# A change to a kernel

A Trainium2 kernel in Tile for eight cores. Each change is traced through the code before it is run; then its result is given, and at the end why.

## The reference

~~~python
import math
import jax, jax.numpy as jnp
from jax import lax
import numpy as np
D_MODEL = 1024
BATCH = 1
SEQ = 256
DEPTH = 2
N_MIXERS = 2
N_HEADS = 16
HEAD_DIM = D_MODEL // N_HEADS
D_ATTN = N_HEADS * HEAD_DIM
DILATED_GROUPS = ((128, 1), (512, 4), (2048, 16))
N_GROUPS = len(DILATED_GROUPS)
BLOCK = 128
D_FF = 7 * D_MODEL // 2
N_EXPERTS = 8
TOP_K = 2
RMS_EPS = 1e-6
kernel_name = 'hybrid_dilated_stickbreaking_moe'
def rmsnorm(x, g):
    xf = x.astype(jnp.float32)
    y = xf * lax.rsqrt(jnp.mean(xf * xf, axis=-1, keepdims=True) + RMS_EPS)
    return (y * g.astype(jnp.float32)).astype(x.dtype)
def alibi_slopes(n):
    return jnp.asarray(2.0 ** (-8.0 * np.arange(1, n + 1) / n), dtype=jnp.float32)
def dilated_window_branch(q, k, v, window, dilation, slopes):
    b, s, h, dh = q.shape
    span = window // dilation
    n_prev = -(-span // BLOCK)
    sub_len = s // dilation
    nb = -(-sub_len // BLOCK)
    sub_pad = nb * BLOCK
    def to_sub(t):
        t = t.reshape(b, sub_len, dilation, h, dh).transpose(0, 2, 1, 3, 4)
        t = jnp.pad(t, ((0, 0), (0, 0), (0, sub_pad - sub_len), (0, 0), (0, 0)))
        return t.reshape(b, dilation, nb, BLOCK, h, dh)
    def band(t):
        tp = jnp.pad(t, ((0, 0), (0, 0), (n_prev, 0), (0, 0), (0, 0), (0, 0)))
        return jnp.concatenate([tp[:, :, i:i + nb] for i in range(n_prev + 1)], axis=3)
    qb = to_sub(q)
    kband = band(to_sub(k))
    vband = band(to_sub(v)).astype(jnp.float32)
    nk = (n_prev + 1) * BLOCK
    a = jnp.arange(BLOCK)[:, None]
    m = jnp.arange(nk)[None, :]
    rel = n_prev * BLOCK + a - m
    kpos = (jnp.arange(nb) * BLOCK)[:, None, None] + (a - rel)[None]
    valid = ((rel >= 0) & (rel <= span))[None] & (kpos >= 0)
    bias = -slopes[:, None, None] * (rel * dilation).astype(jnp.float32)[None]
    scores = jnp.einsum('brnqhd,brnkhd->brnhqk', qb, kband,
                        preferred_element_type=jnp.float32) * (1.0 / math.sqrt(dh))
    scores = jnp.where(valid[None, None, :, None], scores + bias, -jnp.inf)
    s_max = jnp.max(scores, axis=-1, keepdims=True)
    p = jnp.exp(scores - s_max)
    z = jnp.sum(p, axis=-1)
    out = jnp.einsum('brnhqk,brnkhd->brnqhd', p, vband)
    z_q = z.transpose(0, 1, 2, 4, 3)
    out = out / z_q[..., None]
    lse = s_max[..., 0].transpose(0, 1, 2, 4, 3) + jnp.log(z_q)
    out = out.reshape(b, dilation, sub_pad, h, dh)[:, :, :sub_len]
    out = out.transpose(0, 2, 1, 3, 4).reshape(b, s, h, dh)
    lse = lse.reshape(b, dilation, sub_pad, h)[:, :, :sub_len]
    lse = lse.transpose(0, 2, 1, 3).reshape(b, s, h)
    return out, lse
def dilated_mixer(hn, w_in, w_out, slopes):
    b, s, _ = hn.shape
    proj = (hn @ w_in).reshape(b, s, N_GROUPS, 3, N_HEADS, HEAD_DIM)
    outs, lses = [], []
    for g, (window, dilation) in enumerate(DILATED_GROUPS):
        o, l = dilated_window_branch(proj[:, :, g, 0], proj[:, :, g, 1], proj[:, :, g, 2],
                                     window, dilation, slopes)
        outs.append(o)
        lses.append(l)
    wts = jax.nn.softmax(jnp.stack(lses, axis=0), axis=0)
    y = jnp.sum(wts[..., None] * jnp.stack(outs, axis=0), axis=0)
    return y.reshape(b, s, D_ATTN).astype(hn.dtype) @ w_out
def stick_breaking_mixer(hn, w_qkv, w_out):
    b, s, _ = hn.shape
    qkv = (hn @ w_qkv).reshape(b, s, 3, N_HEADS, HEAD_DIM)
    q, k, v = qkv[:, :, 0], qkv[:, :, 1], qkv[:, :, 2]
    scale = 1.0 / math.sqrt(HEAD_DIM)
    outs = []
    for blk in range(s // BLOCK):
        start = blk * BLOCK
        end = start + BLOCK
        z = jnp.einsum('bqhd,bkhd->bhqk', q[:, start:end], k[:, :end],
                       preferred_element_type=jnp.float32) * scale
        t_idx = start + jnp.arange(BLOCK)[:, None]
        s_idx = jnp.arange(end)[None, :]
        strict = s_idx < t_idx
        log_beta = jax.nn.log_sigmoid(z)
        log_1mb = jnp.where(strict, jax.nn.log_sigmoid(-z), 0.0)
        after = lax.cumsum(log_1mb, axis=3, reverse=True) - log_1mb
        att = jnp.where(strict, jnp.exp(log_beta + after), 0.0)
        outs.append(jnp.einsum('bhqk,bkhd->bqhd', att, v[:, :end].astype(jnp.float32)))
    y = jnp.concatenate(outs, axis=1)
    return y.reshape(b, s, D_ATTN).astype(hn.dtype) @ w_out
def swiglu(hn, w_gate_up, w_down):
    g, u = jnp.split(hn @ w_gate_up, 2, axis=-1)
    return (jax.nn.silu(g) * u) @ w_down
def moe_swiglu(hn, w_router, w_gate_up, w_down):
    logits = jnp.einsum('bsd,de->bse', hn, w_router, preferred_element_type=jnp.float32)
    top_val, top_idx = lax.top_k(logits, TOP_K)
    top_w = jax.nn.softmax(top_val, axis=-1)
    gates = jnp.sum(jax.nn.one_hot(top_idx, N_EXPERTS, dtype=jnp.float32) * top_w[..., None], axis=-2)
    y = jnp.zeros_like(hn)
    for e in range(N_EXPERTS):
        y = y + gates[..., e:e + 1].astype(hn.dtype) * swiglu(hn, w_gate_up[e], w_down[e])
    return y
def setup_float32(seed: int = 0) -> dict:
    key = jax.random.key(0)
    ks = jax.random.split(key, 14)
    n_a = (DEPTH + 1) // 2
    n_b = DEPTH // 2
    def w(k, shape, fan_in):
        return jax.random.normal(k, shape, jnp.float32) * (fan_in ** -0.5)
    return {
        'x': jax.random.normal(ks[0], (BATCH, SEQ, D_MODEL), jnp.float32),
        'mix_norm': 1.0 + 0.02 * jax.random.normal(ks[1], (DEPTH, D_MODEL), jnp.float32),
        'ffn_norm': 1.0 + 0.02 * jax.random.normal(ks[2], (DEPTH, D_MODEL), jnp.float32),
        'dil_w_in': w(ks[3], (n_a, D_MODEL, N_GROUPS * 3 * D_ATTN), D_MODEL),
        'dil_w_out': w(ks[4], (n_a, D_ATTN, D_MODEL), D_ATTN),
        'sb_w_qkv': w(ks[5], (n_b, D_MODEL, 3 * D_ATTN), D_MODEL),
        'sb_w_out': w(ks[6], (n_b, D_ATTN, D_MODEL), D_ATTN),
        'ffn_w_gate_up': w(ks[7], (n_a, D_MODEL, 2 * D_FF), D_MODEL),
        'ffn_w_down': w(ks[8], (n_a, D_FF, D_MODEL), D_FF),
        'moe_w_router': w(ks[9], (n_b, D_MODEL, N_EXPERTS), D_MODEL),
        'moe_w_gate_up': w(ks[10], (n_b, N_EXPERTS, D_MODEL, 2 * D_FF), D_MODEL),
        'moe_w_down': w(ks[11], (n_b, N_EXPERTS, D_FF, D_MODEL), D_FF),
        'final_norm': 1.0 + 0.02 * jax.random.normal(ks[12], (D_MODEL,), jnp.float32),
    }
def reference_float32(x, mix_norm, ffn_norm, dil_w_in, dil_w_out, sb_w_qkv, sb_w_out,
              ffn_w_gate_up, ffn_w_down, moe_w_router, moe_w_gate_up, moe_w_down, final_norm):
    slopes = alibi_slopes(N_HEADS)
    h = x
    for i in range(DEPTH):
        j = i // 2
        hn = rmsnorm(h, mix_norm[i])
        if i % N_MIXERS == 0:
            h = h + dilated_mixer(hn, dil_w_in[j], dil_w_out[j], slopes)
        else:
            h = h + stick_breaking_mixer(hn, sb_w_qkv[j], sb_w_out[j])
        hn = rmsnorm(h, ffn_norm[i])
        if i % 2 == 0:
            h = h + swiglu(hn, ffn_w_gate_up[j], ffn_w_down[j])
        else:
            h = h + moe_swiglu(hn, moe_w_router[j], moe_w_gate_up[j], moe_w_down[j])
    return rmsnorm(h, final_norm)
_drawn_inputs = setup_float32
def setup_float32(seed=0):
    import zlib
    import numpy as np
    out = dict(_drawn_inputs(seed))
    spreads = {}
    factors = {}
    for name, (base, spread) in spreads.items():
        noise = np.random.default_rng([zlib.crc32(name.encode()), seed]).standard_normal(out[name].shape)
        drawn = base * np.exp(spread * noise) if base else spread * noise
        out[name] = __import__('jax').numpy.asarray(drawn.astype(out[name].dtype))
    for name, factor in factors.items():
        out[name] = (out[name] * factor).astype(out[name].dtype)
    return out
def setup_inputs():
    return {k: jnp.asarray(v).astype(jnp.bfloat16) for k, v in setup_float32(0).items()}
def reference(**inputs):
    out = reference_float32(**{k: v.astype(jnp.float32) for k, v in inputs.items()})
    return jax.tree.map(lambda v: v.astype(jnp.bfloat16), out)
~~~

## The kernel

This version passes the check below. Parts that the changes do not touch are left out, as marked.

~~~python
import numpy as np
import ml_dtypes
from concourse import mybir
import concourse.bass as bass
BF = mybir.dt.bfloat16
F32 = mybir.dt.float32
I32 = mybir.dt.int32
AF = mybir.ActivationFunctionType
OP = mybir.AluOpType
AX = mybir.AxisListType
ALL = [list(range(8))]
NEG = -1e30
EPS = 1e-6
def input_shard_spec():
    m = ("core_a", "core_b", "hbm")
    return {
        "moe_w_gate_up": (None, m, None, None),
        "moe_w_down": (None, m, None, None),
        "dil_w_out": (None, m, None),
        "sb_w_out": (None, m, None),
        "ffn_w_down": (None, m, None),
    }
def _consts():
    bf = ml_dtypes.bfloat16
    i = np.arange(128)
    ident = np.eye(128, dtype=np.float32)
    sut = np.where(i[:, None] < i[None, :], 1.0, 0.0).astype(np.float32)
    cst = np.stack([ident, sut], 1).astype(bf)
    sl = 2.0 ** (-8.0 * np.arange(1, 17) / 16)
    ab = (sl[:, None] * np.arange(256)[None, :]).astype(np.float32)
    hi = ab.astype(bf)
    lo = (ab - hi.astype(np.float32)).astype(bf)
    al = np.stack([hi.reshape(8, 512), lo.reshape(8, 512)], 1).reshape(16, 512)
    onehot = np.zeros((8, 128, 8), np.float32)
    for e in range(8):
        onehot[e, :, e] = 1
    onehot = onehot.reshape(1024, 8)
    return cst, al, onehot
def kernel(tc, ins, outs):
    nc = tc.nc
    out = outs[0]
    V, S, T, G = nc.vector, nc.scalar, nc.tensor, nc.gpsimd
    ET = mybir.EngineType
    cst_np, al_np, oh_np = _consts()
    cst_d = nc.inline_tensor(cst_np)
    al_d = nc.inline_tensor(al_np)
    oh_d = nc.inline_tensor(oh_np)
    with tc.sbuf_pool(name="w", bufs=1) as W, tc.sbuf_pool(name="s", bufs=1) as P:
        x = ins["x"]
        class Region:
            def __init__(self, m, nm):
                self.t = W.tile([128, 4096], BF, name=f"{nm}{m}", tag=f"wg{m}")
                self.o = 0
            def cut(self, shape, dt=BF):
                n = int(np.prod(shape[1:])) * (2 if dt == F32 else 1)
                ap = self.t[0:shape[0], self.o:self.o + n]
                self.o += n
                assert self.o <= 4096
                if dt == F32:
                    ap = ap.bitcast(F32)
                if len(shape) == 3:
                    ap = ap.rearrange("p (a b) -> p a b", a=shape[1])
                if len(shape) == 4:
                    ap = ap.rearrange("p (a b c) -> p a b c", a=shape[1], b=shape[2])
                return ap
        Z7, Z8, Z9, Z10, Z11, Z12, Z13 = (Region(m, "z") for m in range(7, 14))
        xt = Z7.cut([128, 2, 1024])
# ... lines 68 to 72 left out
        prs = [Z9.cut([128, 3, 384]) for _ in range(2)]
        mb = Z9.cut([128, 2, 384])
        al = Z9.cut([128, 2, 256])
        yT = Z9.cut([128, 256])
        pts = [Z10.cut([128, 3, 384]) for _ in range(2)]
# ... lines 78 to 85 left out
        onesF = Z9.cut([128, 64], F32)
        zms = [Z12.cut([128, 384], F32) for _ in range(2)]
        zxs, sps, ats = ([Z12.cut([128, 384]) for _ in range(2)] for _ in range(3))
        hid = Z11.cut([112, 4, 256])
        fsg = [Z11.cut([112, 256], F32) for _ in range(4)]
        fur = [Z11.cut([112, 256], F32) for _ in range(2)]
        idt = P.tile([128, 2, 128], BF, name="idt")
        cst = P.tile([128, 5, 128], BF, name="cst")
        graw = P.tile([128, 128], BF, name="graw")
        graw2 = P.tile([128, 128], BF, name="graw2")
        oh = P.tile([128, 8], F32, name="oh")
        iota = P.tile([128, 256], BF, name="iota")
        wr16 = Z7.cut([8, 1024])
        wr = P.tile([128, 8, 8], F32, name="wr")
        qmat = P.tile([128, 2, 224], BF, name="qmat")
        rep = P.tile([128, 32], F32, name="rep")
        onef = P.tile([1, 128], F32, name="onef")
        two = P.tile([128, 128], BF, name="two")
        idb = P.tile([128, 2, 128], F32, name="idb")
        gtok = P.tile([128, 256], BF, name="gtok")
        htok = P.tile([128, 256], F32, name="htok")
        identF = idb[:, 0, :]
        slab0 = W.tile([128, 7, 1024], BF, name="slab0", tag="sl0")
        slab1 = W.tile([128, 2, 8, 448], BF, name="slab1", tag="sl1")
        slab2 = W.tile([128, 7, 1024], BF, name="slab2", tag="sl2")
        slab3 = W.tile([128, 7, 1024], BF, name="slab3", tag="sl3")
        def win(g, q):
            c = q * 3 + g
            sl = slab0[:, c, :] if c < 7 else slab2[:, c - 7, :]
            return sl.rearrange("p (k c) -> p k c", k=8)
        wo = slab2[:, 2, :]
        fd = slab2[0:112, 3:7, :]
        fgu = slab1
        def sqkv(q):
            return slab3[:, q, :].rearrange("p (k c) -> p k c", k=8)
        so = slab3[:, 3, :]
        V.memset(xo[:], 0.0)
        V.memset(graw[:], 0.0)
        V.memset(graw2[:], 0.0)
        V.memset(al, 0.0)
        SYNC = mybir.DependencyInfo(mybir.DependencyClass.Sync, mybir.DependencyReason.DATA)
        def dma(**kw):
            return tc.keep_in_program_order(nc.sync.dma_start(**kw))
        def act_set(name):
            tc.keep_in_program_order(S.preload_act_table_set(name))
        LNEXP, SILU = "natural_log_exp_and_others", "silu_and_others"
        def adma(**kw):
            return tc.keep_in_program_order(nc.scalar.dma_start(**kw))
        dma(out=xt[:, 0, :], in_=x[0, 0:128, :])
        dma(out=xt[:, 1, :], in_=x[0, 128:256, :])
        pid = nc.sync.partition_id()
        adma(out=idt[:], in_=cst_d[:, :, :])
        adma(out=graw[0:16, :], in_=ins["mix_norm"].rearrange("l (f p) -> (l f) p", p=128))
        act_set(LNEXP)
        w_in = ins["dil_w_in"]
        def load_win(g, q):
            dma(out=win(g, q), in_=w_in[0, :, bass.ds(pid * 128 + (g * 3072 + q * 1024), 128)].rearrange("(k p) c -> p k c", p=128))
        for g in range(3):
            for q in range(2):
                load_win(g, q)
                if g == 0 and q == 0:
                    dma(out=al[0:2], in_=al_d[bass.ds(pid * 2, 2), :].rearrange("p (h s) -> p h s", h=2))
            if g == 0:
                dma(out=graw2[0:16, :], in_=ins["ffn_norm"].rearrange("l (f p) -> (l f) p", p=128))
                dma(out=graw2[16:24, :], in_=ins["final_norm"].rearrange("(f p) -> f p", p=128))
                dma(out=xo[0:32, :], in_=x[0, bass.ds(pid * 32, 32), :])
        for g in range(3):
            load_win(g, 2)
        dma(out=wo, in_=ins["dil_w_out"][0, :, :])
        wgu = ins["ffn_w_gate_up"]
        for kh in range(2):
            for u in range(2):
# ... lines 158 to 161 left out
        def fd_half(kh):
            return (1.4, lambda: dma(out=fd[:, 2 * kh:2 * kh + 2, :],
                                     in_=ins["ffn_w_down"][0, kh * 224:(kh + 1) * 224, :].rearrange("(j p) f -> p j f", p=112)))
        def gt(q):
            return (0.05, lambda: dma(out=gtok[q * 32:(q + 1) * 32, :],
                                      in_=ins["final_norm"][q * 256:(q + 1) * 256].unsqueeze(0).to_broadcast([32, 256])))
        def sq_load(q):
            return (1.46, lambda: dma(
                out=sqkv(q), in_=wq[0, :, bass.ds(pid * 128 + q * 1024, 128)].rearrange("(k p) c -> p k c", p=128)))
        stream += [fd_half(0), (0.1, lambda: dma(out=oh[:], in_=oh_d[bass.ds(pid * 128, 128), :])), gt(0),
# ... lines 172 to 175 left out
        def ld_wg(m, u, kh):
            if m not in wg:
                wg[m] = W.tile([128, 2, 8, 256], BF, name=f"wg{m}", tag=f"wg{m}")
            return dma(out=wg[m][:, u, kh * 4:(kh + 1) * 4, :],
                       in_=mw[0, 0, kh * 512:(kh + 1) * 512, u * 3584 + m * 256:u * 3584 + (m + 1) * 256].rearrange("(k p) c -> p k c", p=128))
        for m in range(14):
# ... lines 182 to 185 left out
        def ld_wd(m, k0, kn):
            if m not in wd:
                wd[m] = W.tile([128, 28, 256], BF, name=f"wd{m}", tag=f"sl{m}")
            return dma(out=wd[m][:, k0:k0 + kn, :],
                       in_=md[0, 0, k0 * 128:(k0 + kn) * 128, m * 256:(m + 1) * 256].rearrange("(k p) c -> p k c", p=128))
        KF = 20
        KP = [[7, 7, 7, 7]] * 3 + [[7, 7, 6, 4, 2, 2]]
# ... lines 193 to 195 left out
                stream.append((0.2 * kn, lambda m=m, k0=k0, kn=kn: ld_wd(m, k0, kn)))
                k0 += kn
        def pump(us, after=None):
            first = True
            while stream and us > 0:
                t, th = stream.pop(0)
                d = th()
                if first and after is not None:
                    tc.add_manual_dep(d.ins, after.ins.name, SYNC)
                first = False
                us -= t
        pump(5.1)
        ntri, none_, mean, ones, maskT = (cst[:, j, :] for j in range(5))
        ident, sut = idt[:, 0, :], idt[:, 1, :]
        G.memset(ones, 1.0)
        G.memset(none_, -1.0)
        G.memset(mean, 1.0 / 1024)
        G.memset(two[:], 1.0)
        dif, *dmod = (zms[0][:, i * 128:(i + 1) * 128].bitcast(I32) for i in range(3))
        G.iota(dif, [[-1, 128]], base=128, channel_multiplier=1, allow_small_or_imprecise_dtypes=True)
        mbv = mb.rearrange("p o (g s) -> p o g s", g=3)
        for g, dil in ((1, 4), (2, 16)):
            V.tensor_scalar(out=dmod[g - 1], in0=dif, scalar1=dil - 1, scalar2=None, op0=OP.bitwise_and)
            V.tensor_scalar(out=mbv[:, 1, g, :], in0=dmod[g - 1], scalar1=0.0, scalar2=None, op0=OP.is_equal)
            V.scalar_tensor_tensor(out=mbv[:, 0, g, :], in0=dif, scalar=128.0, in1=mbv[:, 1, g, :], op0=OP.is_ge, op1=OP.mult)
        V.tensor_scalar(out=mbv[:, 0, 0, :], in0=dif, scalar1=128.0, scalar2=None, op0=OP.is_ge)
        V.tensor_scalar(out=mbv[:, 1, 0, :], in0=dif, scalar1=128.0, scalar2=None, op0=OP.is_le)
        V.tensor_scalar(out=mb, in0=mb, scalar1=1.0, scalar2=-NEG, op0=OP.subtract, op1=OP.mult)
        G.memset(onef[:], 1.0)
        G.memset(onesF, 1.0)
        G.iota(iota[:], [[1, 256]], base=0, channel_multiplier=0, allow_small_or_imprecise_dtypes=True)
        G.memset(qmat[:], 0.0)
        G.tensor_copy(identF, ident)
        G.tensor_scalar(out=ntri, in0=sut, scalar1=1.0, scalar2=None, op0=OP.subtract)
        G.tensor_scalar(out=maskT, in0=sut, scalar1=1.0, scalar2=-NEG, op0=OP.subtract, op1=OP.mult)
        hT = P.tile([128, 8, 32], F32, name="hT")
        gT = P.tile([128, 5, 8], F32, name="gT")
        ev = [P.tile([128, 8, 256], BF, name=f"ev{j}") for j in range(2)]
        rs = P.tile([128, 8, 256], BF, name="rs")
        part = P.tile([128, 8, 256], BF, name="part")
        hn16 = [P.tile([128, 256], BF, name=f"hn16_{j}") for j in range(2)]
        rown = [P.tile([1, 32], F32, name=f"rown{j}") for j in range(2)]
        rall = [P.tile([1, 8, 32], F32, name=f"rall{j}") for j in range(2)]
        xtok = P.tile([32, 1024], BF, name="xtok")
        xall = ev[0][:].rearrange("p (b r) f -> p b (r f)", b=2)
        gall = P.tile([128, 2, 9], F32, name="gall")
        yfin = P.tile([128, 256], BF, name="yfin")
        eps = P.tile([128, 1], F32, name="eps")
        G.memset(eps[:], EPS)
        sgs = [P.tile([128, 256], F32, name=f"msg{i}") for i in range(2)]
# ... lines 246 to 248 left out
        def rms_rstd(outt, ms):
            n = outt.shape[0]
            tmp = P.tile(list(outt.shape), F32, name="rtmp", tag="rtmp", bufs=2)
            last["ln"] = S.activation(tmp[:], ms, AF.Ln, bias=eps[0:n])
            last["rstd"] = S.activation(outt, tmp[:], AF.Exp, scale=-0.5)
        def owner_scale(ps, gi, out16):
            pv = ps.rearrange("p (f t) -> p f t", f=8)
            return V.tensor_tensor(out=out16.rearrange("p (f t) -> p f t", f=8), in0=pv,
                                   in1=gT[:, gi, :].unsqueeze(2).to_broadcast([128, 8, 32]), op=OP.mult)
        def owner_rstd(ps_pool, ps, rstd):
            pv = ps.rearrange("p (f t) -> p f t", f=8)
            sq = P.tile([128, 8, 32], BF, name="sqn", tag="sq")
            S.activation(sq[:], pv, AF.Square)
            ms = ps_pool.tile([128, 512], F32, name="msn", tag="mm")
            for f in range(8):
                T.matmul(ms[0:1, 0:32], mean[:, 0:1], sq[:, f, :], start=(f == 0), stop=(f == 7))
            V.tensor_copy(hT[:], pv)
            rms_rstd(rstd, ms[0:1, 0:32])
        def warm(pool, n, **kw):
            ps = pool.tile([128, 512], F32, name="warm", **kw)
            for _ in range(n):
                tc.keep_in_program_order(T.matmul(ps[:], ident, cst[:, 0:4, :].rearrange("p a b -> p (a b)"), start=True, stop=True))
        def evac(i, o, inn):
            return V.tensor_copy(o, inn) if i % 2 == 0 else S.copy(o, inn)
        def put_part(ps_pool, lhs, rhs, nk, part_t):
            evs = []
            for j in range(4):
                ps = ps_pool.tile([128, 512], F32, name="po", tag="zt", bufs=4)
                for ff in range(2):
                    f = 2 * j + ff
                    for k in range(nk):
                        T.matmul(ps[:, ff * 256:(ff + 1) * 256], lhs(k, f), rhs(k), start=(k == 0), stop=(k == nk - 1))
                dst = part_t.rearrange("p s (f t) -> p f s t", f=8)[:, 2 * j:2 * j + 2]
                evs.append(evac(j, dst, ps[:].rearrange("p (f s t) -> p f s t", f=2, s=8)))
            return evs
        ss = P.tile([128, 2], F32, name="ss")
        rs0 = P.tile([128, 2], F32, name="rs0")
        shared = [rs[:]] + [e[:] for e in ev] + [gall[:]] + [r[:] for r in rall]
        with tc.collective(replica_groups=ALL, shared_outs=shared, sems=17) as cc:
            sems = list(cc.sems)
            def exchange_sum(j, pool):
                inc = cc.remote_dma_broadcast_einops(rs[:], part[:], remote_sem=sems[j], rearrange="R p S f -> S p R f")
                cc.wait_inc(sems[j], inc, acquire=[rs[:]])
                ps = pool.tile([128, 512], F32, name="rsum", tag="mm")
                T.matmul(ps[:, 0:256], identF, hT[:].rearrange("p f t -> p (f t)"), start=True, stop=False)
                for r in range(8):
                    T.matmul(ps[:, 0:256], ident, rs[:, r, :], start=False, stop=(r == 7))
                return ps[:, 0:256]
            def all_gather(j, dst, src, pat, sizes=None):
                inc = cc.remote_dma_broadcast_einops(dst, src, remote_sem=sems[j], repeat=pat, sizes=sizes)
                cc.wait_inc(sems[j], inc, acquire=[dst])
            with tc.psum_pool(name="pa", bufs=1) as PA, tc.manual_schedule(engines={ET.PE, ET.DVE, ET.Activation}):
                sc = [PA.tile([128, 3, 512], F32, name="sc", tag="sc", bufs=2) for _ in range(2)]
                def masks(h):
                    s_ = sc[h]
                    for bank, (o, kb) in enumerate(((0, 0), (1, 0), (0, 1))):
                        T.matmul(s_[:, bank, 0:384], ident, mb[:, o, :], start=True, stop=False)
                    for bank, (o, kb) in enumerate(((0, 0), (1, 0), (0, 1))):
                        T.matmul(s_[:, bank, 0:384], two[:], al[:, h, kb * 128:(kb + 1) * 128].unsqueeze(1).to_broadcast([128, 3, 128]), start=False, stop=False)
                def scores(h, gs):
                    hs = slice(h * 64, h * 64 + 64)
                    for bank, (qb, kb) in enumerate(((0, 0), (1, 0), (1, 1))):
                        for g in gs:
                            T.matmul(sc[h][:, bank, g * 128:(g + 1) * 128], qf[hs, g, qb * 128:(qb + 1) * 128],
                                     kT[hs, g, kb * 128:(kb + 1) * 128], start=False, stop=(g == 2))
                for _ in range(7):
                    T.matmul(sc[0][:, 0, 0:384], none_, cst[:, 1:4, :].rearrange("p a b -> p (a b)"), start=True, stop=True)
                gps = PA.tile([128, 128], BF, name="gps", tag="mm", bufs=2)
                T.transpose(gps[:], graw[:], ident)
                V.tensor_copy(gT[:, 0:2, :], gps[:, 0:16].rearrange("p (a f) -> p a f", a=2))
                for b in range(2):
                    S.activation(junk[:], xt[:, b, :], AF.Square, scale=1.0 / 32, accum_out=ss[:, b:b + 1])
                for half in range(2):
                    tp = PA.tile([128, 4, 256], BF, name="tp", tag="mm", bufs=2)
                    for i in range(4):
                        f = half * 4 + i
                        for b in range(2):
                            T.transpose(tp[:, i, b * 128:(b + 1) * 128], xt[:, b, f * 128:(f + 1) * 128], ident)
                    for i in range(4):
                        f = half * 4 + i
                        if i == 3:
                            S.activation(hnT[:, f, :], tp[:, i, :], AF.Copy, scale=gT[:, 0, f:f + 1])
                        else:
                            V.tensor_scalar(out=hnT[:, f, :], in0=tp[:, i, :], scalar1=gT[:, 0, f:f + 1], scalar2=None, op0=OP.mult)
                rms_rstd(rs0[:], ss[:])
                masks(0)
                masks(1)
                rb = PA.tile([128, 256], F32, name="rb", tag="mm", bufs=2)
                one_ = Z7.cut([128, 128])
                G.memset(one_, 1.0)
                for b in range(2):
                    V.tensor_scalar(out=drow[:, b, :], in0=ident, scalar1=rs0[:, b:b + 1], scalar2=None, op0=OP.mult)
                    T.matmul(rb[:, b * 128:(b + 1) * 128], one_, drow[:, b, :], start=True, stop=True)
                S.copy(rrow0[:], rb[:])
                for g in range(3):
                    for q in range(2):
                        ps = PA.tile([128, 512], F32, name="qk", tag="mm", bufs=2)
                        for k in range(8):
                            T.matmul(ps[:, 0:256], win(g, q)[:, k, :], hnT[:, k, :], start=(k == 0), stop=(k == 7))
                        if q == 0:
                            V.scalar_tensor_tensor(out=qf[:, g, :], in0=ps[:, 0:256], scalar=0.125, in1=rrow0[:], op0=OP.mult, op1=OP.mult)
                        else:
                            V.tensor_tensor(out=kT[:, g, :], in0=ps[:, 0:256], in1=rrow0[:], op=OP.mult)
                    if g == 1:
                        gps = PA.tile([128, 128], BF, name="gps2", tag="mm", bufs=2)
                        T.transpose(gps[:], graw2[:], ident)
                        V.tensor_copy(gT[:, 2:5, :], gps[:, 0:24].rearrange("p (a f) -> p a f", a=3))
                        for half in range(2):
                            tp = PA.tile([128, 4, 128], BF, name="tpo", tag="mm", bufs=2)
                            for f in range(4):
                                T.transpose(tp[:, f, :], xo[:, (half * 4 + f) * 128:(half * 4 + f + 1) * 128], ident)
                            V.tensor_copy(hT[:, half * 4:half * 4 + 4, :], tp[:, :, 0:32])
                        for h in range(2):
# ... lines 362 to 364 left out
                vps = [PA.tile([128, 512], F32, name="vps", tag="mm", bufs=2) for _ in range(2)]
# ... lines 366 to 372 left out
                nmx, z, rz = ([[P.tile([128, 1], F32, name=f"{nm}{h}{j}") for j in range(2)] for h in range(2)] for nm in ("nmx", "z", "rz"))
                for j in range(2):
                    for h in range(2):
                        V.tensor_reduce(out=nmx[h][j][:], in_=sc[h][:, bks[j], 0:384], axis=AX.XY, op=OP.max, negate=True)
                        S.activation(prs[h][:, bks[j], :], sc[h][:, bks[j], 0:384], AF.Exp, bias=nmx[h][j][:], accum_out=z[h][j][:])
                def vout(b):
                    o, i = vt[:, b].rearrange("p g c -> p (g c)"), vps[b][:, 0:384]
                    if b == 0:
                        V.tensor_scalar(out=o, in0=i, scalar1=rs0[:, b:b + 1], scalar2=None, op0=OP.mult)
                    else:
                        S.activation(o, i, AF.Copy, scale=rs0[:, b:b + 1])
                def flip(h):
                    tp = PA.tile([128, 3, 1024], BF, name="ptp", tag="sc", bufs=2)
                    for g in range(3):
                        for bank in range(3):
                            T.transpose(tp[:, g, bank * 128:(bank + 1) * 128], prs[h][:, bank, g * 128:(g + 1) * 128], ident)
                    V.tensor_copy(pts[h][:, 0:2, :], tp[:, 0:2, 0:384])
                    S.copy(pts[h][:, 2, :], tp[:, 2, 0:384])
                def invz(h):
                    for j in range(2):
                        V.reciprocal(rz[h][j][:], z[h][j][:])
                    for j in range(2):
                        V.tensor_scalar(out=dgs[h][:, j, :], in0=identF, scalar1=rz[h][j][:], scalar2=None, op0=OP.mult)
# ... lines 396 to 401 left out
                rzp = PA.tile([128, 512], F32, name="rzp", tag="mm", bufs=2)
                yps = PA.tile([128, 512], F32, name="yps", tag="mm", bufs=2)
# ... lines 404 to 412 left out
            with tc.psum_pool(name="pb", bufs=3) as PB:
# ... lines 414 to 421 left out
                wps = PB.tile([128, 8, 8], BF, name="wps", tag="mm")
# ... lines 423 to 433 left out
                def spread(j):
                    ps = PB.tile([128, 512], F32, name="rrp", tag="zt", bufs=4)
                    T.matmul(ps[:, 0:256], onef[:], rall[j][:].rearrange("p r t -> p (r t)"), start=True, stop=True)
                    S.copy(rrs[j], ps[:, 0:256])
                    return rrs[j]
                rhs0 = ev[0][:].rearrange("p r (f t) -> p f r t", f=8)
                for j in range(4):
                    gu = PB.tile([112, 2, 256], F32, name="gu", tag="mm")
# ... lines 442 to 463 left out
                with tc.manual_schedule(engines={ET.PE, ET.DVE, ET.Activation}):
                    def proj(q, nm):
                        ps = PB.tile([128, 512], F32, name=nm, tag="mm")
                        for k in range(8):
                            T.matmul(ps[:, 0:256], sqkv(q)[:, k, :], rhs1[:, k], start=(k == 0), stop=(k == 7))
                        return ps[:, 0:256]
# ... lines 470 to 476 left out
                    def zmask(lst):
                        zt = PB.tile([128, 512], F32, name="zt", tag="zt", bufs=4)
                        T.matmul(zt[:, 0:128], ident, maskT, start=True, stop=False)
                        T.matmul(zt[:, 256:384], ident, maskT, start=False, stop=False)
                        lst.append(zt)
                    def zscore(zt, h, last_):
                        hs = slice(h * 64, h * 64 + 64)
                        T.matmul(zt[:, 0:128], kS[hs, 0:128], qS[hs, 0:128], start=False, stop=False)
                        T.matmul(zt[:, 128:256], kS[hs, 0:128], qS[hs, 128:256], start=False, stop=False)
                        T.matmul(zt[:, 256:384], kS[hs, 128:256], qS[hs, 128:256], start=False, stop=last_)
# ... lines 487 to 502 left out
                    vtp = PB.tile([128, 2, 128], BF, name="vtp", tag="mm")
# ... lines 504 to 512 left out
                    yps = PB.tile([128, 512], F32, name="yps2", tag="mm")
# ... lines 514 to 523 left out
                sq = P.tile([128, 8, 32], BF, name="sqr", tag="sq")
                S.activation(sq[:], pv, AF.Square)
                hg = P.tile([128, 8, 32], F32, name="hgr", tag="hg")
                V.tensor_tensor(out=hg[:], in0=pv, in1=gT[:, 3, :].unsqueeze(2).to_broadcast([128, 8, 32]), op=OP.mult)
                hg16 = P.tile([128, 8, 32], BF, name="hg16", tag="hg16")
                V.tensor_copy(hg16[:], hg[:])
                lg = PB.tile([128, 512], F32, name="lg", tag="mm")
# ... lines 531 to 534 left out
                lgs = P.tile([32, 9], F32, name="lgs")
                S.copy(lgs[:], lg[0:32, 0:9])
                all_gather(7, gall[:], lgs[:], "R (b t) e -> S (R t) b e", {"b": 2, "t": 16})
                for j in range(2):
                    tp = PB.tile([32, 512], BF, name="xtp", tag="mm")
# ... lines 540 to 546 left out
            with tc.psum_pool(name="pm", bufs=2) as PB:
                pps = PB.tile([128, 512], F32, name="pps", tag="mm")
                gus = [PB.tile([128, 2, 256], F32, name=f"mgu{i}", bufs=1) for i in range(4)]
                early = tc.manual_schedule(engines={ET.PE, ET.DVE, ET.Activation})
                early.__enter__()
                top = P.tile([128, 2, 8], F32, name="top")
                for b in range(2):
                    V.max(out=top[:, b, :], in_=gall[:, b, 0:8])
                ge8 = P.tile([128, 2, 8], F32, name="ge8")
                V.tensor_tensor(out=ge8[:], in0=gall[:, :, 0:8], in1=oh[:].unsqueeze(1).to_broadcast([128, 2, 8]), op=OP.mult)
                le = P.tile([128, 2], F32, name="le")
                V.tensor_reduce(out=le[:], in_=ge8[:], axis=AX.X, op=OP.add)
                sel16 = P.tile([128, 2], BF, name="sel16")
                V.tensor_tensor(out=sel16[:], in0=le[:], in1=top[:, :, 1], op=OP.is_ge)
                rst = P.tile([128, 2], F32, name="rst")
                rms_rstd(rst[:], gall[:, :, 8])
                sr = P.tile([128, 2], F32, name="sr")
                V.tensor_tensor(out=sr[:], in0=sel16[:], in1=rst[:], op=OP.mult)
                T.matmul(pps[:, 2:3], ones, sel16[:, 0:1], start=True, stop=False)
                T.matmul(pps[:, 2:3], ones, sel16[:, 1:2], start=False, stop=False)
                T.matmul(pps[:, 0:2], sut, sel16[:], start=False, stop=False)
                T.matmul(pps[:, 1:2], ones, sel16[:, 0:1], start=False, stop=True)
                hp = PB.tile([128, 2, 128], F32, name="hp", tag="zt", bufs=2)
                for f in range(8):
                    q = f // 2
                    T.matmul(hp[q * 32:(q + 1) * 32, f % 2, :], hT[:, f, :], identF, start=True, stop=True)
                S.copy(htok[:].rearrange("p (a b) -> p a b", a=2), hp[:])
                ci = P.tile([1, 4], I32, name="ci")
                V.tensor_scalar(out=ci[:, 0:1], in0=pps[0:1, 2:3], scalar1=1.0, scalar2=None, op0=OP.max)
                pos = P.tile([128, 2], F32, name="pos")
                V.tensor_copy(pos[:], pps[:, 0:2])
                C = 256
                Sel = P.tile([128, 2, C], BF, name="Sel")
                SelG = P.tile([128, 2, C], BF, name="SelG")
                for b in range(2):
                    V.tensor_scalar(out=Sel[:, b, :], in0=iota[:], scalar1=pos[:, b:b + 1], scalar2=sr[:, b:b + 1], op0=OP.is_equal, op1=OP.mult)
                td = P.tile([128, 2], F32, name="td")
                V.tensor_tensor(out=td[:], in0=top[:, :, 0], in1=top[:, :, 1], op=OP.subtract)
                V.tensor_tensor(out=td[:], in0=td[:], in1=rst[:], op=OP.mult)
                te = P.tile([128, 2], F32, name="te")
                S.activation(te[:], td[:], AF.Exp, scale=-1.0)
                for i in range(2):
                    V.memset(gus[i][:, 1, :], 0.0)
                act_set(SILU)
                engs = {ET.PE: T, ET.Activation: S, ET.DVE: V}
# ... lines 592 to 594 left out
                for en, eng in engs.items():
                    rN[en] = eng.shape_register(0)
                    eng.move_shape([rN[en]], [[(1, nN)]])
                def dyn(ap, en, r=None):
                    return ap.shape_from_register((r or rN)[en])
                xe = ev[1]
                rN2 = {}
# ... lines 602 to 604 left out
                for m in range(4):
                    ps = PB.tile([128, 2, 256], F32, name="xps", tag=("mm", "zt")[m % 2])
# ... lines 607 to 615 left out
                for i in range(2, 4):
                    V.memset(gus[i][:, 1, :], 0.0)
                big = P.tile([1, 1], F32, name="big")
                V.tensor_scalar(out=big[:], in0=pps[0:1, 2:3], scalar1=128.0, scalar2=None, op0=OP.is_gt)
                V.tensor_scalar(out=ci[:, 1:2], in0=big[:], scalar1=255.0, scalar2=1.0, op0=OP.mult, op1=OP.add)
                V.tensor_scalar(out=ci[:, 2:3], in0=big[:], scalar1=127.0, scalar2=1.0, op0=OP.mult, op1=OP.add)
                ta = P.tile([128, 2], F32, name="ta")
                V.tensor_scalar(out=ta[:], in0=te[:], scalar1=1.0, scalar2=None, op0=OP.add)
                tr = P.tile([128, 2], F32, name="tr")
                V.reciprocal(tr[:], ta[:])
                w2 = P.tile([128, 2], F32, name="w2")
                V.tensor_tensor(out=w2[:], in0=te[:], in1=tr[:], op=OP.mult)
                V.tensor_tensor(out=tr[:], in0=tr[:], in1=w2[:], op=OP.subtract)
                ge = P.tile([128, 2], F32, name="ge")
                V.tensor_tensor(out=ge[:], in0=le[:], in1=top[:, :, 0], op=OP.is_ge)
                V.tensor_tensor(out=ge[:], in0=ge[:], in1=tr[:], op=OP.mult)
                V.tensor_tensor(out=w2[:], in0=w2[:], in1=sel16[:], op=OP.mult)
                V.tensor_tensor(out=ge[:], in0=ge[:], in1=w2[:], op=OP.add)
                for b in range(2):
                    V.tensor_scalar(out=SelG[:, b, :], in0=iota[:], scalar1=pos[:, b:b + 1], scalar2=ge[:, b:b + 1], op0=OP.is_equal, op1=OP.mult)
                SelT = P.tile([128, 2, 256], BF, name="SelT")
                hd = [ev[0][:, j, :] for j in range(8)]
                for j in range(28):
# ... lines 639 to 648 left out
                    if j == 4:
                        for cb in range(2):
                            tp = PB.tile([128, 512], BF, name="stp", tag="zt", bufs=2)
                            for b in range(2):
                                T.transpose(tp[:, b * 128:(b + 1) * 128], SelG[:, b, cb * 128:(cb + 1) * 128], ident)
                            V.tensor_copy(SelT[:, cb, :], tp[:, 0:256])
                        nT = nc.values_load(ci[0:1, 1:2], engines=(ET.PE, ET.Activation), min_val=1, max_val=256, skip_runtime_bounds_check_because=why)
                        nF = nc.values_load(ci[0:1, 2:3], engines=(ET.PE, ET.Activation), min_val=1, max_val=128, skip_runtime_bounds_check_because=why)
# ... lines 657 to 662 left out
                    wt = wg[j // 2]
                    gu = gus[j % 4]
                    for u in range(2):
                        for k in range(8):
                            T.matmul(dyn(gu[:, u, :], ET.PE), wt[:, u, k, (j % 2) * 128:(j % 2 + 1) * 128], dyn(xe[:, k, :], ET.PE), start=(k == 0), stop=(k == 7))
                    sg = sgs[j % 2]
                    S.activation(dyn(sg[:], ET.Activation), dyn(gu[:, 0, :], ET.Activation), AF.Silu)
                    V.tensor_tensor(out=hd[j], in0=sg[:], in1=gu[:, 1, :], op=OP.mult)
                early.__exit__(None, None, None)
                ptok = part[:].rearrange("p (b r) f -> p b (r f)", b=2)
                rtok = rs[:].rearrange("p (b r) f -> p b (r f)", b=2)
                def down(m, *hooks):
                    ps = PB.tile([128, 2, 256], F32, name="yd", tag="mm")
                    k0 = 0
                    ks = KP[m] if m < 3 else KP[m][:3]
                    for c, kn in enumerate(ks):
                        if 1 <= c <= len(hooks):
                            hooks[c - 1]()
# ... lines 681 to 686 left out
                def turn(m, done=True):
                    tp = PB.tile([128, 2, 2, 128], F32, name="ytp", tag="zt", bufs=2)
                    for i in range(2):
                        T.matmul(tp[:, 0, i, :], yT8[:, 2 * m + i, 0:128], ident, start=(i == 0), stop=False)
                    for i in range(2):
                        T.matmul(dyn(tp[:, 1, i, :], ET.PE, rF), yT8[:, 2 * m + i, 128:256], dyn(ident, ET.PE, rF), start=False, stop=(done and i == 1))
                    if not done:
                        return tp[:].rearrange("p c i f -> p c (i f)")
                    y = ye[:, :, m * 256:(m + 1) * 256].rearrange("p c (i f) -> p c i f", i=2)
                    S.copy(y[:, 0], tp[:, 0])
                    S.activation(dyn(y[:, 1], ET.Activation, rF), dyn(tp[:, 1], ET.Activation, rF), AF.Copy)
                def scatter(m):
                    fs = slice(m * 256, m * 256 + 256)
                    for b in range(2):
                        ps = gus[b]
                        bs = slice(b * 128, b * 128 + 128)
                        T.matmul(ps[:, 0, :], SelT[:, 0, bs], ye[:, 0, fs], start=True, stop=False)
                        T.matmul(dyn(ps[:, 0, :], ET.PE, rT), SelT[:, 1, bs], dyn(ye[:, 1, fs], ET.PE, rT), start=False, stop=True)
                        evac(b, ptok[:, b, fs], ps[:, 0, :])
                def exchange(m):
                    fs = slice(m * 256, m * 256 + 256)
                    sem = sems[(3, 9, 12, 13)[m]]
                    inc = cc.remote_dma_broadcast_einops(rtok[:, :, fs], ptok[:, :, fs], remote_sem=sem,
                                                         rearrange="R (S t) b f -> S (R t) b f", sizes={"t": 16})
                    cc.wait_inc(sem, inc, acquire=[rtok[:, :, fs]])
                with tc.manual_schedule(engines={ET.PE}):
                    def send(m):
                        scatter(m)
                        exchange(m)
                    def third():
                        turn(2)
                        act_set(LNEXP)
                    down(0)
                    down(1, lambda: turn(0), lambda: send(0))
                    down(2, lambda: turn(1), lambda: send(1))
                    down(3, third, lambda: send(2))
                    tp = turn(3, False)
                    fs = slice(768, 1024)
                    k0 = KF
                    for kn in KP[3][3:]:
                        for _ in range(3):
                            T.matmul(gus[3][:, 1, :], ident, SelT[:, 0, :], start=True, stop=True)
                        for k in range(k0, k0 + kn):
                            T.matmul(tp[:, 0, :], hd[k][:, 0:128], wd[3][:, k, :], start=False, stop=False)
                        for k in range(k0, k0 + kn):
                            T.matmul(dyn(tp[:, 1, :], ET.PE, rT), hd[k][:, 128:256], dyn(wd[3][:, k, :], ET.PE, rT), start=False, stop=(k == 27))
                        k0 += kn
                    V.tensor_copy(ye[:, 0, fs], tp[:, 0, :])
                    S.activation(dyn(ye[:, 1, fs], ET.Activation, rT), dyn(tp[:, 1, :], ET.Activation, rT), AF.Copy)
                    send(3)
                    ps = PB.tile([128, 512], F32, name="fsum", tag="mm")
                    hfin = ps[:, 0:256]
                    T.matmul(hfin, identF, htok[:], start=True, stop=False)
                    for q in range(4):
                        for b in range(2):
                            T.matmul(hfin, qmat[:, b, 96 - 32 * q:224 - 32 * q], rtok[:, b, q * 256:(q + 1) * 256], start=False, stop=(q == 3 and b == 1))
                    sqf = P.tile([128, 256], BF, name="sqf", tag="sq")
                    ssf = P.tile([128, 1], F32, name="ssf")
                    S.activation(sqf[:], hfin, AF.Square, scale=1.0 / 32, accum_out=ssf[:])
                    ms = PB.tile([128, 512], F32, name="msf", tag="mm")
                    T.matmul(ms[:, 0:1], idb[:, 1, :], ssf[:], start=True, stop=True)
                rstf = P.tile([128, 1], F32, name="rstf")
                rms_rstd(rstf[:], ms[:, 0:1])
                V.scalar_tensor_tensor(out=yfin[:], in0=hfin, scalar=rstf[:], in1=gtok[:], op0=OP.mult, op1=OP.mult)
                yall = ev[1]
                for hf in range(4):
# ... lines 753 to 758 left out
~~~

## The check

Each version is built for the chip and then run in the instruction-level simulator with its race detector on. The run must end, and the outputs must be finite and agree with the reference within bounds. A version can fail by a data race, a semaphore race, a deadlock, NaN or inf, wrong values, a read of memory that it has not written, or a refusal by the build. The simulator fills memory that was never written with NaN and refuses most reads of bytes that still belong to an earlier tile. Tile gives a tile its slot at its first write; tiles of one tag take their slots in the order in which the code first writes them, while other ready work may be reordered; a deadlock over slots is found when the kernel is built.

## Change 1, to the kernel above

~~~diff
--- before.py
+++ after.py
@@ -122,7 +122,6 @@
         V.memset(xo[:], 0.0)
         V.memset(graw[:], 0.0)
         V.memset(graw2[:], 0.0)
-        V.memset(al, 0.0)
         SYNC = mybir.DependencyInfo(mybir.DependencyClass.Sync, mybir.DependencyReason.DATA)
         def dma(**kw):
             return tc.keep_in_program_order(nc.sync.dma_start(**kw))
@@ -211,16 +210,17 @@
         G.memset(none_, -1.0)
         G.memset(mean, 1.0 / 1024)
         G.memset(two[:], 1.0)
+        tc.keep_in_program_order(V.memset(al, 0.0))
         dif, *dmod = (zms[0][:, i * 128:(i + 1) * 128].bitcast(I32) for i in range(3))
         G.iota(dif, [[-1, 128]], base=128, channel_multiplier=1, allow_small_or_imprecise_dtypes=True)
         mbv = mb.rearrange("p o (g s) -> p o g s", g=3)
         for g, dil in ((1, 4), (2, 16)):
-            V.tensor_scalar(out=dmod[g - 1], in0=dif, scalar1=dil - 1, scalar2=None, op0=OP.bitwise_and)
-            V.tensor_scalar(out=mbv[:, 1, g, :], in0=dmod[g - 1], scalar1=0.0, scalar2=None, op0=OP.is_equal)
-            V.scalar_tensor_tensor(out=mbv[:, 0, g, :], in0=dif, scalar=128.0, in1=mbv[:, 1, g, :], op0=OP.is_ge, op1=OP.mult)
-        V.tensor_scalar(out=mbv[:, 0, 0, :], in0=dif, scalar1=128.0, scalar2=None, op0=OP.is_ge)
-        V.tensor_scalar(out=mbv[:, 1, 0, :], in0=dif, scalar1=128.0, scalar2=None, op0=OP.is_le)
-        V.tensor_scalar(out=mb, in0=mb, scalar1=1.0, scalar2=-NEG, op0=OP.subtract, op1=OP.mult)
+            tc.keep_in_program_order(V.tensor_scalar(out=dmod[g - 1], in0=dif, scalar1=dil - 1, scalar2=None, op0=OP.bitwise_and))
+            tc.keep_in_program_order(V.tensor_scalar(out=mbv[:, 1, g, :], in0=dmod[g - 1], scalar1=0.0, scalar2=None, op0=OP.is_equal))
+            tc.keep_in_program_order(V.scalar_tensor_tensor(out=mbv[:, 0, g, :], in0=dif, scalar=128.0, in1=mbv[:, 1, g, :], op0=OP.is_ge, op1=OP.mult))
+        tc.keep_in_program_order(V.tensor_scalar(out=mbv[:, 0, 0, :], in0=dif, scalar1=128.0, scalar2=None, op0=OP.is_ge))
+        tc.keep_in_program_order(V.tensor_scalar(out=mbv[:, 1, 0, :], in0=dif, scalar1=128.0, scalar2=None, op0=OP.is_le))
+        tc.keep_in_program_order(V.tensor_scalar(out=mb, in0=mb, scalar1=1.0, scalar2=-NEG, op0=OP.subtract, op1=OP.mult))
         G.memset(onef[:], 1.0)
         G.memset(onesF, 1.0)
         G.iota(iota[:], [[1, 256]], base=0, channel_multiplier=0, allow_small_or_imprecise_dtypes=True)
@@ -724,8 +724,7 @@
                     fs = slice(768, 1024)
                     k0 = KF
                     for kn in KP[3][3:]:
-                        for _ in range(3):
-                            T.matmul(gus[3][:, 1, :], ident, SelT[:, 0, :], start=True, stop=True)
+                        T.matmul(gus[3][:, 1, :], ident, SelT[:, 0, :], start=True, stop=True)
                         for k in range(k0, k0 + kn):
                             T.matmul(tp[:, 0, :], hd[k][:, 0:128], wd[3][:, k, :], start=False, stop=False)
                         for k in range(k0, k0 + kn):
~~~

### Trace

1. The diff, hunk by hunk.
 - Hunk 1 deletes `V.memset(al, 0.0)` from the group of memsets ahead of the first DMAs. Buffer: `al`, a `[128, 2, 256]` bf16 cut of `Z9`.
 - Hunk 2 adds `tc.keep_in_program_order(V.memset(al, 0.0))` after `G.memset(two[:], 1.0)`, and wraps nine VectorE instructions that build `mb` (three per trip of a two-trip loop, then three more). Buffers: `al`, `mb`, `dif`, `dmod`. Operands and shapes are unchanged.
 - Hunk 3 cuts the dummy matmuls into `gus[3][:, 1, :]` from three per chunk to one per chunk in the last down projection. It touches one PSUM bank and no semaphore written in the kernel.

2. Hunk 1: which instructions write `al`, and in what code order? Before the change there are two: `V.memset(al, 0.0)` on all 128 partitions, then, in the trip `g == 0 and q == 0`, `dma(out=al[0:2], in_=al_d[bass.ds(pid * 2, 2), :]...)`, which fills partitions 0 and 1 with the hi and lo parts of slope times position. After both, partitions 0 and 1 hold ALiBi data and partitions 2 to 127 hold zero.

3. After the change the code order is as follows.
 - The load loop, first trip: `load_win(0, 0)`, then the DMA into `al[0:2]`.
 - The remaining `load_win` calls, `wo`, the gate-up loads and the stream setup (partly left out), then `pump(5.1)`.
 - `G.memset(ones, 1.0)`, `none_`, `mean`, `two`.
 - `V.memset(al, 0.0)`.
 The memset now comes after the DMA, and its operand is the whole of `al`, not `al[2:]`. Partitions 0 and 1 are inside its range.

4. Are the two writes unordered, so that this is a race? Both go through tiles that the framework tracks, and they overlap on partitions 0 and 1 of the `Z9` region, a write after a write. Tile derives such dependencies from the order in which the code issues accesses. The VectorE memset therefore waits for the DMA's completion semaphore. The Trainium skill's DMA page states that the full increment of 16 means all data has landed, so the wait covers the whole transfer. The accesses are ordered, with the DMA first and the memset second. No race follows from this pair.

5. What do the bytes hold after the memset? For core `pid`, `al_d` rows `2*pid` and `2*pid+1` land in partitions 0 and 1: 512 values each, viewed as `[2, 256]`. The memset then writes 0.0 over all 128 partitions and all 512 elements. Every element of `al` is zero. Does a later printed line refill it? The DMA into `al[0:2]` sits under `if g == 0 and q == 0` and runs once. The printed thunks of the stream write `fd`, `gtok`, `sqkv`, `oh`, `wg` and `wd`. No printed line after the memset writes `al` before the masks.

6. Who reads `al`? Only the second loop in `masks(h)`: `T.matmul(s_[:, bank, 0:384], two[:], al[:, h, kb * 128:(kb + 1) * 128].unsqueeze(1).to_broadcast([128, 3, 128]), start=False, stop=False)`. `two` is all ones, so the product puts the sum over partitions of `al[p, h, k]` into every query row: hi + lo = slope * k. With `al` all zero it adds 0 in each of the three banks and for both heads.
 - Expected, h=0 on core 0: slope 2**-0.5 = 0.707. Bank 0 (kb=0): key 0 gets 0, key 64 gets 45.3, key 127 gets 89.8. Bank 2 (kb=1): key 255 gets 180.3.
 - Obtained: 0 for each.
 The reference bias is -slope*(q-k), which differs from slope*k by a constant per query that is the same in all three dilation groups. That constant drops out of the softmax and of the group weighting, so the term in k is the whole ALiBi effect.

7. Does losing the bias move the output enough? With slope 0.707 the reference weights fall by about half per step away from the query, so few nearby keys dominate. Without the bias the weights come from q·k/8 alone, of unit order, spread over up to 129 keys for dilation 1. The head output becomes a broad average rather than nearly the local value. Core 0 holds slopes 0.707 and 0.5; core 7 holds the mildest, about 0.0055 and 0.0039, where 255 positions still give about 1. Most heads change materially, and the first mixer's sum enters `h`, then every later layer and the router's top-2. All values stay finite: the score is q·k plus the mask's 0 or -1e30, and `V.tensor_reduce(... op=OP.max, negate=True)` still subtracts the maximum.

8. Could the result be NaN instead, from never-written bytes? Partitions 2 to 127 of `al` are written by the memset before `masks(0)`, and that matmul reads after it in code order, so Tile makes PE wait. All 128 partitions are initialised. The NaN suspicion closes on the memset's full range.

9. The wrapped VectorE instructions: can `keep_in_program_order` close a cycle? The memset of `al` waits for an early DMA on the sync queue, issued before `pump` and dependent on no VectorE result except, formerly, the old memset. `dmod` waits for `G.iota(dif, ...)`, which the code places directly ahead. Each `mbv` write waits only for earlier instructions (those that write `dif`, `dmod` or `mbv`), and the final in-place `mb` operation waits for all the `mbv` writes. Every edge points backwards in code order, so no cycle forms. The cost is that VectorE holds these instructions behind the DMA, a delay only. Operands are as before, and the helper already wraps results of `dma_start` and `matmul`.

10. Hunk 3: does anything read the removed dummies? `gus[3]` was last read by `V.tensor_tensor(out=hd[j], in0=sg[:], in1=gu[:, 1, :], op=OP.mult)` at j=27 (27 % 4 = 3). After that `scatter` uses only `gus[0]` and `gus[1]`. `KP[3][3:]` is `[4, 2, 2]`, so dummies go from nine to three. Each has `start=True`, which clears bits only in the bank of `gus[3]`; `tp` is another live tile with its own bank, so its open accumulation with `start=False` is untouched. No wait is paired with the removed instructions. Numbers are unaffected.

11. Weighing. The hunk 3 removals close, and so does the reordering of the `mb` build. The moved memset is met on every schedule: Tile orders it after the DMA, and it erases the two rows that carry ALiBi. The build and the run should end cleanly with finite outputs, while the dilated mixer lacks its positional bias on all eight cores. The forecast is wrong values.

Verdict before the run: it gives wrong values (chance of passing: 3 in 100).

### Result

The version gave wrong values.

~~~text
AssertionError: relative error 3.574831e-01 > 2e-2
assert 0.3574831062295779 < 0.02
~~~

## Trying a fix

Step 5 found it: the relative error 3.574831e-01 against 2e-2 follows from `V.memset(al, 0.0)` erasing the rows loaded by DMA. The memset must precede that DMA in code; a memset of `al[2:]` instead would start at an odd partition. The pinning of the instruction stays.

~~~diff
--- before.py
+++ after.py
@@ -123,4 +123,5 @@
         V.memset(graw[:], 0.0)
         V.memset(graw2[:], 0.0)
+        tc.keep_in_program_order(V.memset(al, 0.0))
         SYNC = mybir.DependencyInfo(mybir.DependencyClass.Sync, mybir.DependencyReason.DATA)
         def dma(**kw):
@@ -211,5 +212,4 @@
         G.memset(mean, 1.0 / 1024)
         G.memset(two[:], 1.0)
-        tc.keep_in_program_order(V.memset(al, 0.0))
         dif, *dmod = (zms[0][:, i * 128:(i + 1) * 128].bitcast(I32) for i in range(3))
         G.iota(dif, [[-1, 128]], base=128, channel_multiplier=1, allow_small_or_imprecise_dtypes=True)
~~~

The zeros now come first and the DMA, ordered after them by the overlap, leaves the slope rows in partitions 0 and 1 for `masks`. Partitions 2 to 127 stay zero. The pinned memset waits for nothing, so it closes no cycle. No tile is added. The failing version already built and ran to its comparison with the pinned `mb` build and fewer dummy matmuls, which leaves only a small risk of a second fault in the values. Chance of passing: 95 in 100.

The patched version passed the check.

The run confirms that zeros first and slope rows second give outputs within bounds, with the pinned `mb` build and the single dummy per chunk kept; no run tested those two alone, and the patched version was not run on a chip. The patch cures the fault. It gives up the memset's later place, but not its pinning. "would start at an odd partition" is false: `al[2:]` starts at partition 2, which is even.

## Why change 1 failed

Tile orders overlapping writes as the code issues them, so the later write in the code decides the bytes. That order comes from the place of the `V.memset(al, 0.0)` line alone. Before the change it stood ahead of the DMA into `al[0:2]`, and nothing else protected the two rows.

A chip would be harmed too, though it was not run: the program itself orders the zeros last.

The trace in hindsight. The forecast was right, by the real cause. Steps 3 and 5 decided it, and they hold. The clean finish with a finite error settles the doubts about a race (4), NaN (8) and a cycle (9). The patched version keeps the pinned `mb` build and the single dummy per chunk of step 10 and passes, so neither brings a second fault there. Steps 5 and 6 rest partly on left-out lines for there being no other writer or reader of `al`; the pass agrees with them. The size of the effect in step 7 was an estimate.

To carry over. When a whole-buffer memset is moved later, list every read and write of that buffer between its old and new place. A read there no longer sees the zeros, and a write that used to land on top of them, such as a partial DMA, is now wiped, in perfect order and with no race to report.
